# A change to a kernel

A Trainium2 kernel in raw Bass. Each change is traced through the code before it is run; then its result is given, and at the end why.

## The inputs

From the reference program:

~~~python
D_MODEL = 1024
BATCH = 1
SEQ = 256
DEPTH = 1
HEAD_DIM = 64
N_FOX_HEADS = D_MODEL // 128
N_DIFF_HEADS = D_MODEL // 256
DIFF_V_DIM = 2 * HEAD_DIM
FOX_WIDTH = N_FOX_HEADS * HEAD_DIM
DIFF_QK_WIDTH = N_DIFF_HEADS * 2 * HEAD_DIM
DIFF_WIDTH = N_DIFF_HEADS * DIFF_V_DIM
MIX_WIDTH = FOX_WIDTH + DIFF_WIDTH
FOX_Q0 = 0
FOX_K0 = FOX_Q0 + FOX_WIDTH
FOX_V0 = FOX_K0 + FOX_WIDTH
FOX_F0 = FOX_V0 + FOX_WIDTH
DIFF_Q0 = FOX_F0 + N_FOX_HEADS
DIFF_K0 = DIFF_Q0 + DIFF_QK_WIDTH
DIFF_V0 = DIFF_K0 + DIFF_QK_WIDTH
IN_WIDTH = DIFF_V0 + DIFF_WIDTH
BLOCK_Q = 128
NUM_BUCKETS = 32
MAX_DISTANCE = 128
N_EXPERTS = 32
TOP_K = 4
D_FF = D_MODEL
SWIGLU_ALPHA = 1.702
SWIGLU_LIMIT = 7.0
MOE_BLOCK = 256
PLE_DIM = 256
NORM_EPS = 1e-6
NEG_INF = -1e30
kernel_name = 'hybrid_fox_diffattn_moe_ple'
_drawn_inputs = setup_inputs
def setup_inputs(seed: int = 0) -> dict:
    key = jax.random.key(seed)
    ks = jax.random.split(key, 26)
    f32 = jnp.float32
    nrm = lambda k, shape, s: jax.random.normal(k, shape, f32) * s
    gain = lambda k, shape: 1.0 + 0.02 * jax.random.normal(k, shape, f32)
    return {
        'x': nrm(ks[0], (BATCH, SEQ, D_MODEL), 1.0),
        'p': nrm(ks[1], (DEPTH, BATCH, SEQ, PLE_DIM), 1.0),
        'rel_bias': nrm(ks[2], (NUM_BUCKETS, N_DIFF_HEADS), 0.3),
        'g_attn': gain(ks[3], (DEPTH, D_MODEL)),
        'w_in': nrm(ks[4], (DEPTH, D_MODEL, IN_WIDTH), D_MODEL ** -0.5),
        'b_f': 3.0 + 0.5 * jax.random.normal(ks[5], (DEPTH, N_FOX_HEADS), f32),
        'g_fox_q': gain(ks[6], (DEPTH, HEAD_DIM)),
        'g_fox_k': gain(ks[7], (DEPTH, HEAD_DIM)),
        'g_diff_q': gain(ks[8], (DEPTH, HEAD_DIM)),
        'g_diff_k': gain(ks[9], (DEPTH, HEAD_DIM)),
        'lambda_q1': nrm(ks[10], (DEPTH, HEAD_DIM), 0.1),
        'lambda_k1': nrm(ks[11], (DEPTH, HEAD_DIM), 0.1),
        'lambda_q2': nrm(ks[12], (DEPTH, HEAD_DIM), 0.1),
        'lambda_k2': nrm(ks[13], (DEPTH, HEAD_DIM), 0.1),
        'g_subln': gain(ks[14], (DEPTH, DIFF_V_DIM)),
        'w_out': nrm(ks[15], (DEPTH, MIX_WIDTH, D_MODEL), MIX_WIDTH ** -0.5),
        'g_mlp': gain(ks[16], (DEPTH, D_MODEL)),
        'w_router': nrm(ks[17], (DEPTH, D_MODEL, N_EXPERTS), D_MODEL ** -0.5),
        'b_router': nrm(ks[18], (DEPTH, N_EXPERTS), 0.01),
        'w1': nrm(ks[19], (DEPTH, N_EXPERTS, D_MODEL, 2 * D_FF), D_MODEL ** -0.5),
        'b1': nrm(ks[20], (DEPTH, N_EXPERTS, 2 * D_FF), 0.01),
        'w2': nrm(ks[21], (DEPTH, N_EXPERTS, D_FF, D_MODEL), D_FF ** -0.5),
        'b2': nrm(ks[22], (DEPTH, N_EXPERTS, D_MODEL), 0.01),
        'g_ple': gain(ks[23], (DEPTH, D_MODEL)),
        'w_ple_gate': nrm(ks[24], (DEPTH, D_MODEL, D_MODEL), D_MODEL ** -0.5),
        'w_ple_proj': nrm(ks[25], (DEPTH, PLE_DIM, D_MODEL), PLE_DIM ** -0.5),
    }
def setup_inputs(seed=0):
    import zlib
    import numpy as np
    out = dict(_drawn_inputs(seed))
    spreads = {}
    factors = {'g_fox_q': 5.014,
     'g_fox_k': 5.149,
     'lambda_q1': 6.816,
     'g_subln': 2.746,
     'b1': 8.0,
     'b2': 8.0,
     'g_ple': 200.0,
     'b_router': 2.892}
    for name, (base, spread) in spreads.items():
        noise = np.random.default_rng([zlib.crc32(name.encode()), seed]).standard_normal(out[name].shape)
        drawn = base * np.exp(spread * noise) if base else spread * noise
        out[name] = __import__('jax').numpy.asarray(drawn.astype(out[name].dtype))
    for name, factor in factors.items():
        out[name] = (out[name] * factor).astype(out[name].dtype)
    return out
~~~

## The kernel

This version passes the check below. Parts that the changes do not touch are left out, as marked.

~~~python
import numpy as np
import concourse.bass as bass
from concourse import mybir
from concourse.alu_op_type import AluOpType as ALU
from contextlib import ExitStack
F32 = mybir.dt.float32
I32 = mybir.dt.int32
U32 = mybir.dt.uint32
ACT = mybir.ActivationFunctionType
X = mybir.AxisListType.X
P = 128
T = 256
TT = T // P
D = 1024
KD = D // P
FOX_HEADS, DIFF_HEADS, HD, DV = 8, 4, 64, 128
AUG = HD + 2
FOX_F0 = 3 * FOX_HEADS * HD
GROUP = 512
GROUP_COL = [0, 512, 1024, FOX_F0 + 8, FOX_F0 + 520, FOX_F0 + 1032]
# ... lines 21 to 27 left out
BUCKETS, VROW = 32, 384
E = 32
TOPK = 4
SLOTS = 64
MORE = T // SLOTS - 1
EXTRA = T * TOPK // SLOTS
ITEMS = E + EXTRA
COLS = ITEMS + 2
RING = 12
CH = 2048
ORDER = ([("proj", 0), ("cum", 0)]
         + [s for u in range(1, 5) for s in (("proj", u), ("qkT", u - 1))]
         + [("proj", 5), ("sc", 0), ("sc", 1)]
         + [("proj", 6), ("pt", 0), ("pt", 1), ("sc", 2), ("sc", 3)]
         + [("proj", 7), ("qkT", 6), ("pv", 0), ("pv", 1), ("pt", 2), ("pt", 3), ("sc", 4), ("sc", 5)]
# ... lines 43 to 51 stand in the diff
    return bass.AP(ap.tensor, ap.offset, dims)
class Turns:
    def __init__(self, eng, sem):
        self.eng, self.sem, self.n, self.base = eng, sem, 0, 0
    def step(self, ins):
        ins.then_inc(self.sem, 1)
        self.n += 1
    def link(self, ins):
        self.step(ins)
        self.eng.wait_ge(self.sem, self.base + self.n)
def build(nc, a, out):
    with ExitStack() as ctx:
        def sb(name, shape, dt=F32):
            return ctx.enter_context(nc.sbuf_tensor(name, shape, dt))
        def sem(name):
            return ctx.enter_context(nc.semaphore(name))
        ring = sb("ring", [P, RING, CH])
        wide = sb("wide", [P, KD, D])
        hres = sb("hres", [P, TT, D])
        xn = sb("xn", [P, TT, D])
        aT = sb("aT", [P, KD, T])
        junk = aT[:, :, :].rearrange("p k t -> p (k t)").rearrange("p (h n) -> p h n", h=TT)
        ident = sb("ident", [P, P])
        upper = sb("upper", [P, P])
        ones = sb("ones", [P, P])
# ... lines 77 to 83 stand in the diff
            v = small[:, col[0]:col[0] + n]
            col[0] += n
            return v if len(shape) == 1 else v.rearrange("p (a b) -> p a b", a=shape[0])
        ssq, rstd, mhalf = cut(TT), cut(TT), cut(8)
        gains = cut(6)
        gq66, gk66, gq2, gk2, gsub, one = (gains[:, i:i + 1] for i in range(6))
        bf, z, zn, ze, logf = cut(8), cut(TT, 8), cut(TT, 8), cut(TT, 8), cut(TT, 8)
        cpos, cneg = cut(TT, 8), cut(TT, 8)
# ... lines 92 to 98 stand in the diff
            v = arena[:, off:off + n]
            if len(shape) == 2:
                v = v.rearrange("p (a b) -> p a b", a=shape[0])
            if len(shape) == 3:
                v = v.rearrange("p (a b c) -> p a b c", a=shape[0], b=shape[1])
            return v
        qkn = [at(0, 8, AUG), at(528, 8, AUG)]
        qkn_flat = [at(0, GROUP), at(528, GROUP)]
        fqT, fkT = at(1056, 8, T), at(3104, 8, T)
        vrow = at(1056, DIFF_HEADS, VROW)
        bucket = at(2592, VROW)
        relb = at(2976, DIFF_HEADS)
        lamv = at(2984, 4, HD)
        lamp = at(3240, 2, HD)
        grow = at(3368, P)
        dqT, dkT = at(5152, 4, T), at(6176, 4, T)
        fv, dv = at(7200, TT, GROUP), at(8224, TT, GROUP)
        t5 = at(9248, DIFF_HEADS, T)
        fmask = at(10272, T)
        S = [at(10528, VROW), at(10912, VROW)]
        PT = [at(11296, VROW), at(11680, VROW)]
        sq = at(12064, GROUP)
        b1r, b2r = at(1056, 2 * D), at(3104, D)
# ... lines 122 to 124 left out
        def take(*shape):
            v = at(o[0], *shape)
            o[0] += int(np.prod(shape))
            return v
# ... lines 129 to 131 left out
        outs = take(2, 512)
        Sel, SG, SGT = take(TT, 2 * SLOTS), take(TT, 3 * SLOTS), take(2, T)
        expert1 = take(2 * SLOTS)
# ... lines 135 to 146 stand in the diff
        ints = sb("ints", [1, EXTRA + 1], I32)
        Y = [ctx.enter_context(nc.psum_tensor(f"sum{i}", [P, 512], F32)) for i in range(4)]
        H = ctx.enter_context(nc.psum_tensor("hidden", [P, 1024], F32))
        GB = ctx.enter_context(nc.psum_tensor("tokens", [P, 512], F32))
        TB = ctx.enter_context(nc.psum_tensor("outputs", [P, 512], F32))
        B = Y + [H[:, 0:512], H[:, 512:1024], GB, TB]
        skew = nc.dram_tensor("skew", (P, DIFF_HEADS * VROW), F32, kind="Internal").ap()
        names = """consts_made mhalf_made gain_ones gain_scaled masked_bucket vec_loaded head_loaded wf_loaded router_loaded
            gcols_T gcols_ready vrow_T vrow_ready skew_stored t5_loaded
            sums_ready mean_ready pow_done xn_ready xT_done xT_ready
            f_done z_ready fe_ready logf_ready cum_done c_ready lam_ready lam_exp
# ... lines 158 to 164 stand in the diff
            dve_turn act_turn pool_turn""".split()
        s = {n: sem(n) for n in names}
        x_loaded = [sem(f"x_loaded{i}") for i in range(TT)]
# ... lines 168 to 173 left out
        def unit_free(eng, u):
            if u in QK_UNITS:
                eng.wait_ge(s["qk_scaled"], QK_UNITS.index(u) + 1)
            else:
                eng.wait_ge(s["v_copied"], V_UNITS.index(u) + 1)
        turned_after, n_turned = {}, 0
        for step, i in ORDER:
# ... lines 181 to 183 left out
        for step, i in ORDER:
# ... lines 185 to 236 left out
        def _(pool):
# ... lines 238 to 257 left out
            def power(src, dst):
                nonlocal k
                k += 1
                pool.wait_ge(s["mean_ready"], k)
# ... lines 262 to 302 stand in the diff
                              (gsub, "g_subln")):
                act.dma_start(dst, a[name].rearrange("a p -> p a")).then_inc(s["head_loaded"], 16)
            for i, name in enumerate(("lambda_q1", "lambda_k1", "lambda_q2", "lambda_k2")):
                act.dma_start(lamv[:, i, :], bass.AP(a[name].tensor, a[name].offset,
                                                     [[0, P], [1, HD]])).then_inc(s["head_loaded"], 16)
            act.dma_start(wr[:, :, :], rows(a["w_router"][0])).then_inc(s["router_loaded"], 16)
            act.wait_ge(s["vrow_T"], 1)
# ... lines 310 to 321 stand in the diff
            tn.link(c.activation(ze, zn, ACT.Exp))
            c.activation(ze, ze, ACT.Ln, bias=one).then_inc(s["fe_ready"], 1)
            def tr_copy(j, dst, src, scale):
# ... lines 325 to 331 stand in the diff
                if step == "proj":
# ... lines 333 to 363 left out
                elif step == "pv" and i >= 8:
                    act.wait_ge(s["pv_done"], i + 1)
# ... lines 366 to 372 stand in the diff
                        tr_copy(j, aT[:, 4 * i:4 * i + 4, tt * P:(tt + 1) * P],
# ... lines 374 to 387 stand in the diff
                for i in range(2):
                    act.wait_ge(s["glu_ready"], 2 * p + (i + 1))
                    c.activation(sig, glu, ACT.Sigmoid, scale=ALPHA).then_inc(s["sig_ready"], 1)
                    if i == 0:
                        act.wait_ge(s["sgt_done"], p + 1)
                        c.copy(SGT.rearrange("p a t -> p (a t)"), GB[:, :]).then_inc(s["sgt_taken"], 1)
                    act.wait_ge(s["hT_done"], 2 * p + (i + 1))
                    c.copy(hT.rearrange("p k c -> p (k c)"), TB[:, :]).then_inc(s["hT_taken"], 1)
# ... lines 396 to 404 stand in the diff
        @block.tensor
        def _(pe):
            mm, tr = nc.tensor.matmul, nc.tensor.transpose
            pe.wait_ge(s["consts_made"], 2)
            pe.wait_ge(s["vec_loaded"], 16 * 5)
            tr(B[0][:, 0:3 * KD], grow[0:3 * KD, :], ident[0:3 * KD, 0:3 * KD]).then_inc(s["gcols_T"], 1)
            pe.wait_ge(s["masked_bucket"], 1)
            for h in range(DIFF_HEADS):
# ... lines 413 to 428 stand in the diff
                for k in range(KD):
                    ins = mm(B[6][:, 8 * tt:8 * tt + 8], aT[:, k, tt * P:(tt + 1) * P], wf[:, k, :],
# ... lines 431 to 433 left out
            def bank_turn():
# ... lines 435 to 440 stand in the diff
                    if i == 0:
                        pe.wait_ge(s["gcols_ready"], 1)
# ... lines 443 to 496 left out
                elif step == "pv":
# ... lines 498 to 506 left out
                        pe.wait_ge(s["v_copied"], 2 if i < 8 else 4)
# ... lines 508 to 513 stand in the diff
                        bank = bank_turn()
                        for b in range(4):
                            ins = tr(bank[:, b * P:(b + 1) * P], xn[:, tt, (4 * i + b) * P:(4 * i + b + 1) * P],
# ... lines 517 to 569 stand in the diff
                        ins = mm(GB[:, k * P:(k + 1) * P], xn[:, tt, (4 * b + k) * P:(4 * b + k + 1) * P],
                                 Sel[:, tt, :], start=(k == 0 and tt == 0), stop=(tt == 1), skip_group_check=True)
                ins.then_inc(s["gath_done"], 1)
            def combine():
                for q in range(4):
                    tt, half = q // 2, q % 2
# ... lines 576 to 586 stand in the diff
                for i in range(2):
# ... lines 588 to 650 left out
            for q in range(4):
                tt, half = q // 2, q % 2
                for k in range(2):
# ... lines 654 to 660 stand in the diff
                pe.wait_ge(s["xT_ready"], 8 + max(q + 1, 2 * tt + 2))
# ... lines 662 to 666 left out
        def _(dve):
            v = nc.vector
# ... lines 669 to 677 stand in the diff
                n_pow += 1
# ... lines 679 to 699 stand in the diff
                dve.wait_ge(s["head_loaded"], 16 * 11)
                tn.link(v.tensor_tensor(lamp, lamv[:, 0:4:2, :], lamv[:, 1:4:2, :], ALU.mult))
                v.tensor_reduce(lam[:, 0:2], lamp, X, ALU.add).then_inc(s["lam_ready"], 1)
# ... lines 703 to 709 stand in the diff
            dve.wait_ge(s["f_done"], 1)
# ... lines 711 to 723 left out
            for step, i in ORDER:
# ... lines 725 to 743 left out
                elif step == "sc":
                    w, bank = S[i % 2], B[2 + i % 2]
                    dve.wait_ge(s["sc_done"], i + 1)
                    if 2 <= i < 10:
                        dve.wait_ge(s["turned"], turned_after["pt", i - 2])
                    elif i >= 10:
                        dve.wait_ge(s["turned"], turned_after["pt", i // 2 + 3])
                    if i == 0:
                        dve.wait_ge(s["consts_made"], 3)
                    if i == 8:
                        dve.wait_ge(s["t5_loaded"], 16)
                    bias = fmask if i < 8 else t5[:, (i - 8) // 2, :]
                    v.tensor_tensor(w[:, 0:P], bank[:, 0:P], bias[:, P:T], ALU.add)
                    v.tensor_tensor(w[:, P:VROW], bank[:, P:VROW], bias, ALU.add).then_inc(s["sc_masked"], 1)
# ... lines 758 to 761 left out
                elif step == "pt" and i < 8:
                    dve.wait_ge(s["exp_done"], 2 * i + 2)
                    tn.link(v.reciprocal(rsum[:, i % 2, :], esum[:, i % 2, :]))
# ... lines 765 to 773 stand in the diff
                                           in1=S[0][:, P:VROW], op0=ALU.mult,
                                           op1=ALU.add).then_inc(s["comb_ready"], 1)
                    dve.wait_ge(s["comb_ready"], i - 7)
                elif step == "pv":
                    bank, n = B[6 + i % 2], HD if i < 8 else DV
                    if i < 8:
                        dve.wait_ge(s["pv_done"], i + 1)
                        r, c0 = rsum[:, i % 2, :], i * HD
                    else:
# ... lines 783 to 853 stand in the diff
            def four(t, n):
# ... lines 855 to 862 left out
            def bias_of(i):
                v.tensor_copy(expert1.rearrange("p (i c) -> p i c", i=2),
                              spread(Eall[:, bass.ds(i, 2)], 2, SLOTS)).then_inc(s["expert_ready"], 1)
            def take_tokens(b):
# ... lines 867 to 881 stand in the diff
            with dve.Fori(0, pairs) as p:
# ... lines 883 to 903 left out
            for q in range(4):
                tt, half = q // 2, q % 2
                h = hres[:, tt, half * 512:(half + 1) * 512]
                v.tensor_tensor(h, Y[q][:, :], h, ALU.add).then_inc(s["y_taken"], 1)
            def embedding():
# ... lines 909 to 915 stand in the diff
# ... lines 916 to 925 left out
    table = np.zeros((BUCKETS + 1, VROW), np.float32)
# ... lines 927 to 935 left out
        table[bucket, n] = 1.0
# ... lines 937 to 950 left out
~~~

## The check

Each version is built for the chip and then run in the instruction-level simulator with its race detector on. The run must end, and the outputs must be finite and agree with the reference within bounds. A version can fail by a data race, a semaphore race, a deadlock, NaN or inf, wrong values, a read of memory that it has not written, or a refusal by the build. The simulator fills memory that was never written with NaN and refuses most reads of bytes that still belong to an earlier tile.

## Change 1, to the kernel above

~~~diff
--- before.py
+++ after.py
@@ -43,9 +43,10 @@
          + [("proj", 8), ("qkT", 7), ("pv", 2), ("pv", 3), ("pt", 4), ("pt", 5), ("sc", 6), ("sc", 7)]
          + [("proj", 9), ("qkT", 8), ("pv", 4), ("pv", 5), ("pt", 6), ("pt", 7)]
          + [("proj", 10), ("qkT", 9), ("pv", 6), ("pv", 7), ("sc", 8), ("sc", 9)]
-         + [("proj", 11), ("pt", 8), ("sc", 10), ("sc", 11)]
-         + [("mix", 0), ("pt", 9), ("sc", 12), ("sc", 13), ("pv", 8), ("pt", 10), ("sc", 14), ("sc", 15), ("pv", 9),
-            ("pt", 11), ("pv", 10), ("pv", 11), ("mix", 1)])
+         + [("proj", 11), ("pt", 8), ("sc", 10), ("sc", 11), ("mix", 0), ("out", 0)]
+         + [("pv", 8), ("pt", 9), ("sc", 12), ("sc", 13), ("out", 1)]
+         + [("pv", 9), ("pt", 10), ("sc", 14), ("sc", 15), ("out", 2)]
+         + [("pv", 10), ("pt", 11), ("out", 3), ("pv", 11), ("mix", 1)])
 def spread(ap, axis, n):
     dims = [list(d) for d in ap.ap]
     dims.insert(axis, [0, n])
@@ -77,7 +78,7 @@
         gcols = sb("gcols", [P, 3 * KD])
         wf = sb("wf", [P, KD, FOX_HEADS])
         wr = sb("wr", [P, KD, E])
-        small = sb("small", [P, 224])
+        small = sb("small", [P, 226])
         col = [0]
         def cut(*shape):
             n = int(np.prod(shape))
@@ -92,7 +93,7 @@
         ms, qr = cut(8), cut(8)
         lam, zlow = cut(6), cut(TT, 8)
         nmax, esum, rsum, nl = cut(2, 2), cut(2, 2), cut(2, 2), cut(2)
-        dms, dr = cut(2), cut(2)
+        dms, dr, dr2 = cut(2), cut(2), cut(2)
         arena = sb("arena", [P, 12576])
         def at(off, *shape):
             n = int(np.prod(shape))
@@ -135,12 +136,13 @@
         P1i, Gi = take(TT, COLS), take(TT, COLS)
         iota1, iotae, iota16, iotap = take(SLOTS), take(E), take(EXTRA), take(1)
         lg, mx8, idxf, e4, es = take(TT, E), take(TT, 8), take(TT, 8), take(TT, 4), take(TT)
-        M, G, P1 = take(TT, E), take(TT, E), take(TT, E)
+        M = take(TT, E)
         oh, ohg = at(4128, TT, 4, E), at(4384, TT, 4, E)
         P1T, GT = at(0, T), at(256, T)
         cnt, extra, offs, over = at(512, 1), at(513, 1), at(514, MORE), at(518, MORE)
-        Er, Eall, Bneg = at(522, MORE, EXTRA), at(570, COLS), at(620, COLS)
+        Er, Eall, Bneg = at(522, MORE, EXTRA), at(570, COLS), at(620, EXTRA + 2)
         nv0 = at(670, TT)
+        mid_junk = at(5152, TT, D)
         brow = at(672, E)
         assert o[0] <= 12576, o[0]
         idx8 = sb("idx8", [P, TT, 8], U32)
@@ -158,7 +160,8 @@
             proj_done sq_ready qk_scaled v_copied qk_ready turned turned_copied
             sc_done sc_masked sc_max exp_done comb_ready pt_done pt_copied pv_done pv_taken dsum_ready
             mixT_done mixT_copied wout_loaded out_done res_ready
-            router_pe router_dve router_act tables_ready b_loaded b_used
+            logits_done top_ready mask_ready gate_exp ranks_done extra_ready byexpert_T byexpert_ready offs_done
+            items_ready tables_done tables_ready iotas_made b_loaded b_used
             b1_cleared chunk_used sel_ready sg_ready expert_ready gath_done gath_taken glu_ready sig_ready
             hid_ready hT_done hT_taken out_taken sgt_done sgt_taken comb_done
             gate_loaded tail_loaded y_taken pT_done pT_ready pp_done gate_done sigmoid_ready gated y_final stored
@@ -262,41 +265,48 @@
                 g.tensor_tensor(dst, src, mhalf[:, 0:src.shape[1]], ALU.pow).then_inc(s["pow_done"], 1)
             for pair in pows["norm"]:
                 power(*pair)
-            pool.wait_ge(s["skew_stored"], 16)
             n = DIFF_HEADS * VROW
             back = bass.AP(skew.tensor, skew.offset + P - 1, [[n - 1, P], [VROW, DIFF_HEADS], [1, T]])
-            pool.dma_start(t5, back).then_inc(s["t5_loaded"], 16)
             for step, i in ORDER:
+                if (step, i) == ("proj", 6):
+                    pool.wait_ge(s["skew_stored"], 16)
+                    pool.dma_start(t5, back).then_inc(s["t5_loaded"], 16)
                 if step == "proj" and i in QK_UNITS:
                     power(*pows["qk"][0])
                 if step == "pv" and i >= 8:
                     power(*pows["sub"][0])
-            pool.wait_ge(s["sc_done"], 8)
-            pool.wait_ge(s["pv_done"], 8)
+            pool.wait_ge(s["pv_done"], 12)
+            pool.wait_ge(s["sc_masked"], 16)
+            g.iota(iota1, [[1, SLOTS]], base=1, channel_multiplier=0,
+                   allow_small_or_imprecise_dtypes=True).then_inc(s["iotas_made"], 1)
+            g.iota(iotae, [[1, E]], base=0, channel_multiplier=0,
+                   allow_small_or_imprecise_dtypes=True).then_inc(s["iotas_made"], 1)
+            g.iota(iota16, [[1, EXTRA]], base=0, channel_multiplier=0,
+                   allow_small_or_imprecise_dtypes=True).then_inc(s["iotas_made"], 1)
+            g.iota(iotap, [[0, 1]], base=0, channel_multiplier=1,
+                   allow_small_or_imprecise_dtypes=True).then_inc(s["iotas_made"], 1)
             g.memset(b1r, 0.0).then_inc(s["b1_cleared"], 1)
             for pair in pows["norm"]:
                 power(*pair)
-            g.iota(iota1, [[1, SLOTS]], base=1, channel_multiplier=0,
-                   allow_small_or_imprecise_dtypes=True).then_inc(s["consts_made"], 1)
-            g.iota(iotae, [[1, E]], base=0, channel_multiplier=0,
-                   allow_small_or_imprecise_dtypes=True).then_inc(s["consts_made"], 1)
-            g.iota(iota16, [[1, EXTRA]], base=0, channel_multiplier=0,
-                   allow_small_or_imprecise_dtypes=True).then_inc(s["consts_made"], 1)
-            g.iota(iotap, [[0, 1]], base=0, channel_multiplier=1,
-                   allow_small_or_imprecise_dtypes=True).then_inc(s["consts_made"], 1)
             for pair in pows["norm"]:
                 power(*pair)
         @block.scalar
         def _(act):
             c = nc.scalar
             tn = Turns(act, s["act_turn"])
+            act.dma_start(bucket[0:BUCKETS + 1, :], a["buckets"]).then_inc(s["vec_loaded"], 16)
+            act.dma_start(relb[0:BUCKETS, :], a["rel_bias"]).then_inc(s["vec_loaded"], 16)
             for i, name in enumerate(("g_attn", "g_mlp", "g_ple")):
                 act.dma_start(grow[i * KD:(i + 1) * KD, :],
                               a[name][0].rearrange("(k p) -> k p", p=P)).then_inc(s["vec_loaded"], 16)
-            act.dma_start(relb[0:BUCKETS, :], a["rel_bias"]).then_inc(s["vec_loaded"], 16)
-            act.dma_start(bucket[0:BUCKETS + 1, :], a["buckets"]).then_inc(s["vec_loaded"], 16)
             act.dma_start(wf[:, :, :], rows(w_in[:, FOX_F0:FOX_F0 + 8])).then_inc(s["wf_loaded"], 16)
             act.dma_start(bf, bass.AP(a["b_f"].tensor, a["b_f"].offset, [[0, P], [1, 8]])).then_inc(s["wf_loaded"], 16)
+            def sums(tt, scratch):
+                c.activation(scratch[:, tt, :], hres[:, tt, :], ACT.Square,
+                             accum_out=ssq[:, tt:tt + 1]).then_inc(s["sums_ready"], 1)
+            for tt in range(TT):
+                act.wait_ge(x_loaded[tt], 16)
+                sums(tt, junk)
             act.wait_ge(s["gain_ones"], 1)
             for dst, name in ((gq66[0:HD], "g_fox_q"), (gk66[0:HD], "g_fox_k"), (gq2[0:HD], "g_diff_q"),
                               (gq2[HD:P], "g_diff_q"), (gk2[0:HD], "g_diff_k"), (gk2[HD:P], "g_diff_k"),
@@ -310,12 +320,6 @@
             for h in range(DIFF_HEADS):
                 ins = c.copy(vrow[:, h, :], B[2 + h][:, 0:VROW])
             ins.then_inc(s["vrow_ready"], 1)
-            def sums(first):
-                for tt in range(TT):
-                    first(tt)
-                    c.activation(junk[:, tt, :], hres[:, tt, :], ACT.Square,
-                                 accum_out=ssq[:, tt:tt + 1]).then_inc(s["sums_ready"], 1)
-            sums(lambda tt: act.wait_ge(x_loaded[tt], 16))
             act.wait_ge(s["lam_ready"], 1)
             c.activation(lam[:, 2:4], lam[:, 0:2], ACT.Exp).then_inc(s["lam_exp"], 1)
             act.wait_ge(s["z_ready"], 1)
@@ -325,7 +329,6 @@
                 act.wait_ge(s["turned"], j + 1)
                 c.activation(dst, src, ACT.Copy if isinstance(scale, float) else ACT.Identity,
                              scale=scale).then_inc(s["turned_copied"], 1)
-            act.wait_ge(s["head_loaded"], 16 * 11)
             act.wait_ge(s["gain_scaled"], 1)
             j = 0
             for step, i in ORDER:
@@ -366,7 +369,7 @@
                     act.wait_ge(s["pow_done"], powers_before[step, i])
                     for b in range(TT):
                         ins = c.activation(sq[:, b * DV:(b + 1) * DV], B[6 + i % 2][:, b * DV:(b + 1) * DV],
-                                           ACT.Square, accum_out=dms[:, b:b + 1])
+                                           ACT.Square, scale=rsum[:, 0, b:b + 1], accum_out=dms[:, b:b + 1])
                         ins.then_inc(s["dsum_ready"], 1)
                 elif step == "mix":
                     for tt in range(TT):
@@ -374,14 +377,12 @@
                                 TRB[j % 2][:, :].rearrange("p (h t) -> p h t", h=4), gsub if i else 1.0)
                         j += 1
             act.dma_start(brow[0:1, :], a["b_router"]).then_inc(s["router_loaded"], 16)
-            def after_out(tt):
+            for tt in range(TT):
                 act.wait_ge(s["res_ready"], 2 * tt + 2)
-                act.wait_ge(s["out_done"], 4)
-            sums(after_out)
-            act.wait_ge(s["router_dve"], 1)
-            for tt in range(TT):
+                sums(tt, mid_junk)
+                act.wait_ge(s["top_ready"], tt + 1)
                 c.activation(e4[:, tt, :], mx8[:, tt, 0:TOPK], ACT.Exp, bias=nv0[:, tt:tt + 1],
-                             accum_out=es[:, tt:tt + 1]).then_inc(s["router_act"], 1)
+                             accum_out=es[:, tt:tt + 1]).then_inc(s["gate_exp"], 1)
             act.wait_ge(s["tables_ready"], 1)
             n = act.value_load(ints[0:1, EXTRA:EXTRA + 1], min_val=0, max_val=EXTRA)
             with act.Fori(0, (n + 1) // 2 + E // 2) as p:
@@ -396,9 +397,9 @@
                     act.wait_ge(s["chunk_used"], 2 * RING * p + (i + 1) * RING)
                     c.copy(outs[0:SLOTS, i, :], TB[0:SLOTS, :])
                     c.copy(outs[SLOTS:P, 1 - i, :], TB[SLOTS:P, :]).then_inc(s["out_taken"], 1)
-            def after_moe(tt):
+            for tt in range(TT):
                 act.wait_ge(s["y_taken"], 2 * tt + 2)
-            sums(after_moe)
+                sums(tt, junk)
             for q in range(4):
                 act.wait_ge(s["gate_done"], q + 1)
                 c.activation(ring[:, q, 0:512], Y[q][:, :], ACT.Sigmoid).then_inc(s["sigmoid_ready"], 1)
@@ -413,16 +414,16 @@
                 ins = mm(B[2 + h][:, 0:VROW], spread(relb[0:BUCKETS + 1, h], 1, P), bucket[0:BUCKETS + 1, :],
                          start=True, stop=True)
             ins.then_inc(s["vrow_T"], 1)
-            def turn_x(k, banks, first):
-                for tt in range(TT):
-                    pe.wait_ge(s["xn_ready"], TT * k + tt + 1)
-                    for b in range(2):
-                        first(2 * tt + b)
-                        for j in range(4):
-                            ins = tr(banks[2 * tt + b][:, j * P:(j + 1) * P],
-                                     xn[:, tt, (4 * b + j) * P:(4 * b + j + 1) * P], ident[:, :])
-                        ins.then_inc(s["xT_done"], 1)
-            turn_x(0, B[2:6], lambda q: pe.wait_ge(s["vrow_ready"], 1))
+            def turn_x(k, tt, banks):
+                pe.wait_ge(s["xn_ready"], TT * k + tt + 1)
+                for b in range(2):
+                    for m in range(4):
+                        ins = tr(banks[2 * tt + b][:, m * P:(m + 1) * P],
+                                 xn[:, tt, (4 * b + m) * P:(4 * b + m + 1) * P], ident[:, :])
+                    ins.then_inc(s["xT_done"], 1)
+            pe.wait_ge(s["vrow_ready"], 1)
+            for tt in range(TT):
+                turn_x(0, tt, B[2:6])
             pe.wait_ge(s["wf_loaded"], 32)
             for tt in range(TT):
                 pe.wait_ge(s["xT_ready"], 2 * tt + 2)
@@ -435,6 +436,13 @@
                 if j >= 2:
                     pe.wait_ge(s["turned_copied"], j - 1)
                 return TRB[j % 2]
+            def project(q, part):
+                tt, half = q // 2, q % 2
+                for k in range(4 * part, 4 * part + 4):
+                    ins = mm(B[q][:, :], aT[:, k, tt * P:(tt + 1) * P], wide[:, k, half * 512:(half + 1) * 512],
+                             start=(k == 0), stop=(k == KD - 1))
+                if part:
+                    ins.then_inc(s["out_done"], 1)
             for step, i in ORDER:
                 if step == "proj":
                     g, tt = i // 2, i % 2
@@ -508,6 +516,15 @@
                     mm(bank[:, 0:n], w[:, 0:P], v[0], start=True, stop=True)
                     mm(bank[:, n:2 * n], w[:, P:T], v[0], start=True, stop=False)
                     mm(bank[:, n:2 * n], w[:, T:VROW], v[1], start=False, stop=True).then_inc(s["pv_done"], 1)
+                elif step == "out":
+                    if i == 0:
+                        pe.wait_ge(s["wout_loaded"], 16)
+                        pe.wait_ge(s["turned_copied"], turned_after["mix", 0])
+                    if i < 2:
+                        unit_free(pe, 10 + i)
+                    else:
+                        pe.wait_ge(s["sc_masked"], 13 + i)
+                    project(i, 0)
                 elif step == "mix":
                     pe.wait_ge(s["pv_taken"], 12 if i else 8)
                     for tt in range(TT):
@@ -517,53 +534,29 @@
                                      ident[:, :])
                         ins.then_inc(s["turned"], 1)
                         j += 1
-            pe.wait_ge(s["wout_loaded"], 16)
-            pe.wait_ge(s["turned_copied"], j)
-            for q, bank in enumerate((B[0], B[1], B[2], B[3])):
-                tt, half = q // 2, q % 2
-                for k in range(KD):
-                    ins = mm(bank[:, :], aT[:, k, tt * P:(tt + 1) * P], wide[:, k, half * 512:(half + 1) * 512],
-                             start=(k == 0), stop=(k == KD - 1))
-                ins.then_inc(s["out_done"], 1)
-            turn_x(1, B[4:8], lambda q: None)
-            pe.wait_ge(s["router_loaded"], 32)
-            pe.wait_ge(s["res_ready"], 4)
-            for tt in range(TT):
+            def router(tt):
                 pe.wait_ge(s["xT_ready"], 4 + 2 * tt + 2)
                 for k in range(KD):
-                    mm(B[0][:, tt * E:(tt + 1) * E], aT[:, k, tt * P:(tt + 1) * P], wr[:, k, :],
-                       start=(k == 0), stop=False)
-                ins = mm(B[0][:, tt * E:(tt + 1) * E], ones[0:1, :], brow[0:1, :], start=False, stop=True)
-            ins.then_inc(s["router_pe"], 1)
-            pe.wait_ge(s["router_dve"], 2)
-            mm(B[1][:, 0:E], upper[:, :], M[:, 0, :], start=True, stop=True)
-            mm(B[1][:, E:2 * E], ones[:, :], M[:, 0, :], start=True, stop=False)
-            mm(B[1][:, E:2 * E], upper[:, :], M[:, 1, :], start=False, stop=True)
-            mm(B[1][0:E, 2 * E:2 * E + 1], M[:, 0, :], ones[:, 0:1], start=True, stop=False)
-            mm(B[1][0:E, 2 * E:2 * E + 1], M[:, 1, :], ones[:, 0:1], start=False, stop=True) \
-                .then_inc(s["router_pe"], 1)
-            pe.wait_ge(s["router_dve"], 3)
-            for q, src in enumerate((P1, G)):
-                for tt in range(TT):
-                    ins = tr(B[2][0:E, q * T + tt * P:q * T + (tt + 1) * P], src[:, tt, :], ident[:, :])
-            ins.then_inc(s["router_pe"], 1)
-            mm(B[3][0:E, 0:1], upper[0:E, 0:E], extra[0:E, :], start=True, stop=True)
-            mm(B[3][0:1, 1:2], ones[0:E, 0:1], extra[0:E, :], start=True, stop=True).then_inc(s["router_pe"], 1)
-            pe.wait_ge(s["router_dve"], 4)
-            for tt in range(TT):
-                mm(B[4][:, tt * COLS:(tt + 1) * COLS], P1T[0:E, tt * P:(tt + 1) * P], Eall[0:E, :],
-                   start=True, stop=False)
-                mm(B[4][:, tt * COLS:(tt + 1) * COLS], ones[0:E, :], Bneg[0:E, :], start=False, stop=True)
-                mm(B[4][:, (TT + tt) * COLS:(TT + tt + 1) * COLS], GT[0:E, tt * P:(tt + 1) * P], Eall[0:E, :],
-                   start=True, stop=True)
-            mm(B[5][0:1, 0:EXTRA], iotap[0:E, :], Eall[0:E, E:ITEMS], start=True, stop=True) \
-                .then_inc(s["router_pe"], 1)
-            pe.wait_ge(s["b_loaded"], 32)
-            for q in range(4):
-                tt, half = q // 2, q % 2
-                ins = mm(Y[q][:, :], GT[0:E, tt * P:(tt + 1) * P], b2r[0:E, half * 512:(half + 1) * 512],
-                         start=True, stop=False, skip_group_check=True)
-            ins.then_inc(s["b_used"], 1)
+                    mm(B[tt][:, 0:E], aT[:, k, tt * P:(tt + 1) * P], wr[:, k, :], start=(k == 0), stop=False)
+                mm(B[tt][:, 0:E], ones[0:1, :], brow[0:1, :], start=False, stop=True).then_inc(s["logits_done"], 1)
+            pe.wait_ge(s["turned_copied"], j)
+            project(0, 1)
+            project(1, 1)
+            project(2, 1)
+            turn_x(1, 0, B[4:8])
+            project(3, 1)
+            pe.wait_ge(s["router_loaded"], 32)
+            pe.wait_ge(s["res_ready"], 2)
+            router(0)
+            turn_x(1, 1, B[4:8])
+            router(1)
+            pe.wait_ge(s["mask_ready"], 2)
+            mm(B[2][:, 0:E], upper[:, :], M[:, 0, :], start=True, stop=True)
+            mm(B[2][:, E:2 * E], ones[:, :], M[:, 0, :], start=True, stop=False)
+            mm(B[2][:, E:2 * E], upper[:, :], M[:, 1, :], start=False, stop=True)
+            mm(B[2][0:E, 2 * E:2 * E + 1], M[:, 0, :], ones[:, 0:1], start=True, stop=False)
+            mm(B[2][0:E, 2 * E:2 * E + 1], M[:, 1, :], ones[:, 0:1], start=False, stop=True) \
+                .then_inc(s["ranks_done"], 1)
             def gather(b):
                 for k in range(4):
                     for tt in range(TT):
@@ -576,11 +569,35 @@
                     ins = mm(Y[q][:, :], SGT[:, half, tt * P:(tt + 1) * P], outs[:, half, :],
                              start=False, stop=False, skip_group_check=True)
                 ins.then_inc(s["comb_done"], 1)
-            pe.wait_ge(s["tables_ready"], 1)
             pe.wait_ge(s["sel_ready"], 1)
             gather(0)
+            for q, table in enumerate((P1i, Gi)):
+                for tt in range(TT):
+                    ins = tr(B[4][0:E, q * T + tt * P:q * T + (tt + 1) * P], table[:, tt, 0:E], ident[:, :])
+            ins.then_inc(s["byexpert_T"], 1)
+            pe.wait_ge(s["extra_ready"], 1)
+            mm(B[5][0:E, 0:1], upper[0:E, 0:E], extra[0:E, :], start=True, stop=True)
+            mm(B[5][0:1, 1:2], ones[0:E, 0:1], extra[0:E, :], start=True, stop=True).then_inc(s["offs_done"], 1)
             pe.wait_ge(s["gath_taken"], 1)
             gather(1)
+            pe.wait_ge(s["b_loaded"], 32)
+            pe.wait_ge(s["byexpert_ready"], 1)
+            for q in range(4):
+                tt, half = q // 2, q % 2
+                ins = mm(Y[q][:, :], GT[0:E, tt * P:(tt + 1) * P], b2r[0:E, half * 512:(half + 1) * 512],
+                         start=True, stop=False, skip_group_check=True)
+            ins.then_inc(s["b_used"], 1)
+            pe.wait_ge(s["items_ready"], 1)
+            w = EXTRA + 2
+            for tt in range(TT):
+                mm(TB[:, tt * w:(tt + 1) * w], P1T[0:E, tt * P:(tt + 1) * P], Eall[0:E, E:COLS],
+                   start=True, stop=False)
+                mm(TB[:, tt * w:(tt + 1) * w], ones[0:E, :], Bneg[0:E, :], start=False, stop=True)
+                mm(TB[:, (TT + tt) * w:(TT + tt + 1) * w], GT[0:E, tt * P:(tt + 1) * P], Eall[0:E, E:COLS],
+                   start=True, stop=True)
+            mm(TB[0:1, 4 * w:4 * w + EXTRA], iotap[0:E, :], Eall[0:E, E:ITEMS], start=True, stop=True) \
+                .then_inc(s["tables_done"], 1)
+            pe.wait_ge(s["tables_ready"], 1)
             n = pe.value_load(ints[0:1, EXTRA:EXTRA + 1], min_val=0, max_val=EXTRA)
             pairs = (n + 1) // 2 + E // 2
             with pe.Fori(0, pairs) as p:
@@ -654,7 +671,8 @@
                     ins = mm(B[4 + q][:, :], pT[:, k, tt * P:(tt + 1) * P], wp[:, k, half * 512:(half + 1) * 512],
                              start=(k == 0), stop=(k == 1))
             ins.then_inc(s["pp_done"], 1)
-            turn_x(2, Y, lambda q: pe.wait_ge(s["y_taken"], q + 1))
+            for tt in range(TT):
+                turn_x(2, tt, Y)
             pe.wait_ge(s["gate_loaded"], 16)
             for q in range(4):
                 tt, half = q // 2, q % 2
@@ -669,9 +687,6 @@
             tn = Turns(dve, s["dve_turn"])
             v.memset(gains, 1.0).then_inc(s["gain_ones"], 1)
             v.memset(relb[BUCKETS:BUCKETS + 1, :], NEG).then_inc(s["masked_bucket"], 1)
-            dve.wait_ge(s["gcols_T"], 1)
-            v.tensor_copy(gcols[:, :], B[0][:, 0:3 * KD]).then_inc(s["gcols_ready"], 1)
-            dve.wait_ge(s["gcols_ready"], 1)
             n_pow = 0
             def request(ins):
                 nonlocal n_pow
@@ -679,21 +694,17 @@
                 ins.then_inc(s["mean_ready"], 1)
             def mean(dst, src, n):
                 request(v.tensor_scalar(dst, src, 1.0 / n, EPS, ALU.mult, ALU.add))
-            def norm(k, banks, between):
-                for tt in range(TT):
-                    dve.wait_ge(s["sums_ready"], TT * k + tt + 1)
-                    mean(ssq[:, tt:tt + 1], ssq[:, tt:tt + 1], D)
-                first = n_pow - TT
-                for tt in range(TT):
-                    dve.wait_ge(s["pow_done"], first + tt + 1)
-                    v.tensor_scalar(xn[:, tt, :], hres[:, tt, :], rstd[:, tt:tt + 1], None,
-                                    ALU.mult).then_inc(s["xn_ready"], 1)
-                between()
-                for q in range(4):
-                    tt, b = q // 2, q % 2
-                    dve.wait_ge(s["xT_done"], 4 * k + q + 1)
+            def norm_rows(k, tt):
+                dve.wait_ge(s["sums_ready"], TT * k + tt + 1)
+                mean(ssq[:, tt:tt + 1], ssq[:, tt:tt + 1], D)
+                dve.wait_ge(s["pow_done"], n_pow)
+                v.tensor_scalar(xn[:, tt, :], hres[:, tt, :], rstd[:, tt:tt + 1], None,
+                                ALU.mult).then_inc(s["xn_ready"], 1)
+            def norm_cols(k, tt, banks):
+                for b in range(2):
+                    dve.wait_ge(s["xT_done"], 4 * k + 2 * tt + b + 1)
                     v.tensor_tensor(aT[:, 4 * b:4 * b + 4, tt * P:(tt + 1) * P],
-                                    banks[q][:, :].rearrange("p (k t) -> p k t", k=4),
+                                    banks[2 * tt + b][:, :].rearrange("p (k t) -> p k t", k=4),
                                     spread(gcols[:, KD * k + 4 * b:KD * k + 4 * b + 4], 2, P),
                                     ALU.mult).then_inc(s["xT_ready"], 1)
             def head_constants():
@@ -703,7 +714,14 @@
                 v.tensor_scalar(gq66[0:HD], gq66[0:HD], HD ** -0.5, None, ALU.mult)
                 v.tensor_scalar(gq2, gq2, HD ** -0.5, None, ALU.mult)
                 v.tensor_scalar(gsub, gsub, 1.0 - LAM_INIT, None, ALU.mult).then_inc(s["gain_scaled"], 1)
-            norm(0, B[2:6], head_constants)
+            for tt in range(TT):
+                norm_rows(0, tt)
+            dve.wait_ge(s["gcols_T"], 1)
+            v.tensor_copy(gcols[:, :], B[0][:, 0:3 * KD]).then_inc(s["gcols_ready"], 1)
+            dve.wait_ge(s["gcols_ready"], 1)
+            for tt in range(TT):
+                norm_cols(0, tt, B[2:6])
+            head_constants()
             dve.wait_ge(s["lam_exp"], 1)
             tn.link(v.tensor_tensor(lam[:, 4:5], lam[:, 3:4], lam[:, 2:3], ALU.subtract))
             tn.link(v.tensor_scalar(lam[:, 5:6], lam[:, 4:5], -LAM_INIT, None, ALU.add))
@@ -765,9 +783,8 @@
                 elif step == "pt":
                     dve.wait_ge(s["exp_done"], 4 * (i - 8) + 20)
                     tn.link(v.reciprocal(rsum, esum))
-                    v.tensor_scalar(nl, rsum[:, 1, :], lam[:, 5:6], None, ALU.mult)
-                    v.tensor_scalar(S[0][:, 0:P], S[0][:, 0:P], rsum[:, 0, 0:1], None, ALU.mult)
-                    tn.link(v.tensor_scalar(S[0][:, P:VROW], S[0][:, P:VROW], rsum[:, 0, 1:2], None, ALU.mult))
+                    tn.link(v.scalar_tensor_tensor(out=nl, in0=rsum[:, 1, :], scalar=lam[:, 5:6], in1=esum[:, 0, :],
+                                                   op0=ALU.mult, op1=ALU.mult))
                     v.scalar_tensor_tensor(out=S[0][:, 0:P], in0=S[1][:, 0:P], scalar=nl[:, 0:1],
                                            in1=S[0][:, 0:P], op0=ALU.mult, op1=ALU.add)
                     v.scalar_tensor_tensor(out=S[0][:, P:VROW], in0=S[1][:, P:VROW], scalar=nl[:, 1:2],
@@ -783,71 +800,55 @@
                         dve.wait_ge(s["dsum_ready"], 2 * (i - 8) + 2)
                         mean(dms, dms, DV)
                         dve.wait_ge(s["pow_done"], n_pow)
-                        r, c0 = dr, 512 + (i - 8) * DV
+                        tn.link(v.tensor_tensor(dr2, dr, rsum[:, 0, :], ALU.mult))
+                        r, c0 = dr2, 512 + (i - 8) * DV
                     v.tensor_tensor(xn[:, :, c0:c0 + n], bank[:, 0:2 * n].rearrange("p (t d) -> p t d", t=TT),
                                     spread(r, 2, n), ALU.mult).then_inc(s["pv_taken"], 1)
                     dve.wait_ge(s["pv_taken"], i + 1)
-            for q in range(4):
+            def residual(q):
                 tt, half = q // 2, q % 2
                 dve.wait_ge(s["out_done"], q + 1)
                 h = hres[:, tt, half * 512:(half + 1) * 512]
                 v.tensor_tensor(h, B[q][:, :], h, ALU.add).then_inc(s["res_ready"], 1)
-            norm(1, B[4:8], lambda: None)
-            dve.wait_ge(s["router_pe"], 1)
-            tn.link(v.tensor_copy(lg, B[0][:, 0:TT * E].rearrange("p (t e) -> p t e", t=TT)))
-            for tt in range(TT):
-                ins = v.max(mx8[:, tt, :], lg[:, tt, :])
-            tn.link(ins)
-            v.tensor_scalar(nv0, mx8[:, :, 0], -1.0, None, ALU.mult).then_inc(s["router_dve"], 1)
-            for tt in range(TT):
-                ins = v.max_index(idx8[:, tt, :], mx8[:, tt, :], lg[:, tt, :])
-            tn.link(ins)
-            tn.link(v.tensor_copy(idxf, idx8[:, :, :]))
-            dve.wait_ge(s["consts_made"], 7)
-            tn.link(v.tensor_tensor(oh, spread(spread(iotae, 1, TOPK), 1, TT), spread(idxf[:, :, 0:TOPK], 3, E),
-                                    ALU.is_equal))
-            v.tensor_reduce(M, oh.rearrange("p t j e -> p t e j"), X, ALU.add).then_inc(s["router_dve"], 1)
-            dve.wait_ge(s["router_act"], TT)
-            tn.link(v.reciprocal(es, es))
-            tn.link(v.tensor_tensor(e4, e4, spread(es, 2, TOPK), ALU.mult))
-            tn.link(v.tensor_tensor(ohg, oh, spread(e4, 3, E), ALU.mult))
-            v.tensor_reduce(G, ohg.rearrange("p t j e -> p t e j"), X, ALU.add)
-            dve.wait_ge(s["router_pe"], 2)
-            dve.wait_ge(s["router_dve"], 2)
-            v.tensor_tensor(P1, B[1][:, 0:TT * E].rearrange("p (t e) -> p t e", t=TT), M, ALU.mult)
-            tn.link(v.tensor_copy(cnt[0:E], B[1][0:E, 2 * E:2 * E + 1]))
-            for r in range(MORE):
-                ins = v.tensor_scalar(over[0:E, r:r + 1], cnt[0:E], float(SLOTS * (r + 1)), None, ALU.is_gt)
-            tn.link(ins)
-            v.tensor_reduce(extra[0:E], over[0:E], X, ALU.add).then_inc(s["router_dve"], 1)
+            def top(tt):
+                lgt, m8 = lg[:, tt, :], mx8[:, tt, :]
+                dve.wait_ge(s["logits_done"], tt + 1)
+                tn.link(v.tensor_copy(lgt, B[tt][:, 0:E]))
+                tn.link(v.max(m8, lgt))
+                v.tensor_scalar(nv0[:, tt:tt + 1], m8[:, 0:1], -1.0, None, ALU.mult).then_inc(s["top_ready"], 1)
+                tn.link(v.max_index(idx8[:, tt, :], m8, lgt))
+                tn.link(v.tensor_copy(idxf[:, tt, :], idx8[:, tt, :]))
+                o4 = oh[:, tt]
+                tn.link(v.tensor_tensor(o4, spread(iotae, 1, TOPK), spread(idxf[:, tt, 0:TOPK], 2, E),
+                                        ALU.is_equal))
+                v.tensor_reduce(M[:, tt, :], o4.rearrange("p j e -> p e j"), X, ALU.add).then_inc(s["mask_ready"], 1)
+            def gates(tt):
+                dve.wait_ge(s["gate_exp"], tt + 1)
+                tn.link(v.reciprocal(es[:, tt:tt + 1], es[:, tt:tt + 1]))
+                tn.link(v.tensor_scalar(e4[:, tt, :], e4[:, tt, :], es[:, tt:tt + 1], None, ALU.mult))
+                tn.link(v.tensor_tensor(ohg[:, tt], oh[:, tt], spread(e4[:, tt, :], 2, E), ALU.mult))
+                v.tensor_reduce(Gi[:, tt, 0:E], ohg[:, tt].rearrange("p j e -> p e j"), X, ALU.add)
+            residual(0)
+            residual(1)
+            norm_rows(1, 0)
+            residual(2)
+            norm_cols(1, 0, B[4:8])
+            residual(3)
+            norm_rows(1, 1)
+            dve.wait_ge(s["iotas_made"], 4)
+            top(0)
+            norm_cols(1, 1, B[4:8])
+            gates(0)
             v.memset(Eall, 0.0)
             tn.link(v.memset(Bneg[0:E], 0.0))
             v.tensor_copy(Eall[0:E, 0:E], ident[0:E, 0:E])
-            dve.wait_ge(s["router_dve"], 3)
-            dve.wait_ge(s["router_pe"], 4)
-            v.tensor_copy(arena[0:E, 0:2 * T], B[2][0:E, :])
-            v.tensor_copy(ints[0:1, EXTRA:EXTRA + 1], B[3][0:1, 1:2])
-            tn.link(v.tensor_tensor(offs[0:E, 0:1], B[3][0:E, 0:1], extra[0:E], ALU.subtract))
-            for r in range(1, MORE):
-                ins = v.tensor_scalar(offs[0:E, r:r + 1], offs[0:E, 0:1], float(r), None, ALU.add)
-            tn.link(ins)
-            for r in range(MORE):
-                ins = v.tensor_scalar(Er[0:E, r, :], iota16[0:E], offs[0:E, r:r + 1], over[0:E, r:r + 1],
-                                      ALU.is_equal, ALU.mult)
-            tn.link(ins)
-            tail, base = Eall[0:E, E:ITEMS], Bneg[0:E, E:ITEMS]
-            for r in range(MORE):
-                tn.link(v.tensor_tensor(tail, tail, Er[0:E, r, :], ALU.add))
-                ins = v.scalar_tensor_tensor(out=base, in0=Er[0:E, r, :], scalar=-float(SLOTS * (r + 1)), in1=base,
-                                             op0=ALU.mult, op1=ALU.add)
-                if r < MORE - 1:
-                    tn.link(ins)
-            ins.then_inc(s["router_dve"], 1)
-            dve.wait_ge(s["router_pe"], 5)
-            v.tensor_copy(P1i, B[4][:, 0:TT * COLS].rearrange("p (t i) -> p t i", t=TT))
-            v.tensor_copy(Gi, B[4][:, TT * COLS:2 * TT * COLS].rearrange("p (t i) -> p t i", t=TT))
-            v.tensor_copy(ints[0:1, 0:EXTRA], B[5][0:1, 0:EXTRA]).then_inc(s["tables_ready"], 1)
-            dve.wait_ge(s["tables_ready"], 1)
+            v.memset(outs, 0.0).then_inc(s["out_taken"], 2)
+            v.memset(SGT, 0.0).then_inc(s["sgt_taken"], 1)
+            top(1)
+            gates(1)
+            dve.wait_ge(s["ranks_done"], 1)
+            dve.wait_ge(s["mask_ready"], 2)
+            tn.link(v.tensor_tensor(P1i[:, :, 0:E], B[2][:, 0:TT * E].rearrange("p (t e) -> p t e", t=TT), M, ALU.mult))
             def of_pair(table, i):
                 cols = table[:, :, bass.ds(i, 2)]
                 return spread(cols, 3, SLOTS)
@@ -867,15 +868,46 @@
                 v.tensor_tensor(xsel[:, 4 * b:4 * b + 4, :], GB[:, :].rearrange("p (k c) -> p k c", k=4),
                                 spread(gcols[:, KD + 4 * b:KD + 4 * b + 4], 2, P),
                                 ALU.mult).then_inc(s["gath_taken"], 1)
-            v.memset(outs, 0.0).then_inc(s["out_taken"], 2)
-            v.memset(SGT, 0.0).then_inc(s["sgt_taken"], 1)
             select(0)
+            tn.link(v.tensor_copy(cnt[0:E], B[2][0:E, 2 * E:2 * E + 1]))
+            for r in range(MORE):
+                ins = v.tensor_scalar(over[0:E, r:r + 1], cnt[0:E], float(SLOTS * (r + 1)), None, ALU.is_gt)
+            tn.link(ins)
+            v.tensor_reduce(extra[0:E], over[0:E], X, ALU.add).then_inc(s["extra_ready"], 1)
+            dve.wait_ge(s["gath_done"], 1)
+            take_tokens(0)
+            dve.wait_ge(s["byexpert_T"], 1)
+            v.tensor_copy(arena[0:E, 0:2 * T], B[4][0:E, :]).then_inc(s["byexpert_ready"], 1)
             dve.wait_ge(s["sel_ready"], 1)
             weigh(0)
             bias_of(0)
-            for b in range(2):
-                dve.wait_ge(s["gath_done"], b + 1)
-                take_tokens(b)
+            dve.wait_ge(s["gath_done"], 2)
+            take_tokens(1)
+            dve.wait_ge(s["extra_ready"], 1)
+            dve.wait_ge(s["offs_done"], 1)
+            v.tensor_copy(ints[0:1, EXTRA:EXTRA + 1], B[5][0:1, 1:2])
+            tn.link(v.tensor_tensor(offs[0:E, 0:1], B[5][0:E, 0:1], extra[0:E], ALU.subtract))
+            for r in range(1, MORE):
+                ins = v.tensor_scalar(offs[0:E, r:r + 1], offs[0:E, 0:1], float(r), None, ALU.add)
+            tn.link(ins)
+            for r in range(MORE):
+                ins = v.tensor_scalar(Er[0:E, r, :], iota16[0:E], offs[0:E, r:r + 1], over[0:E, r:r + 1],
+                                      ALU.is_equal, ALU.mult)
+            tn.link(ins)
+            tail, base = Eall[0:E, E:ITEMS], Bneg[0:E, 0:EXTRA]
+            for r in range(MORE):
+                v.tensor_tensor(tail, tail, Er[0:E, r, :], ALU.add)
+                ins = v.scalar_tensor_tensor(out=base, in0=Er[0:E, r, :], scalar=-float(SLOTS * (r + 1)), in1=base,
+                                             op0=ALU.mult, op1=ALU.add)
+                if r < MORE - 1:
+                    tn.link(ins)
+            ins.then_inc(s["items_ready"], 1)
+            dve.wait_ge(s["tables_done"], 1)
+            w = EXTRA + 2
+            v.tensor_copy(P1i[:, :, E:COLS], TB[:, 0:TT * w].rearrange("p (t i) -> p t i", t=TT))
+            v.tensor_copy(Gi[:, :, E:COLS], TB[:, TT * w:2 * TT * w].rearrange("p (t i) -> p t i", t=TT))
+            v.tensor_copy(ints[0:1, 0:EXTRA], TB[0:1, 4 * w:4 * w + EXTRA]).then_inc(s["tables_ready"], 1)
+            dve.wait_ge(s["tables_ready"], 1)
             n = dve.value_load(ints[0:1, EXTRA:EXTRA + 1], min_val=0, max_val=EXTRA)
             pairs = (n + 1) // 2 + E // 2
             before, per = tn.n, 4
@@ -909,7 +941,10 @@
                 dve.wait_ge(s["pT_done"], 1)
                 v.tensor_copy(pT, GB[:, :].rearrange("p (k t) -> p k t", k=2)).then_inc(s["pT_ready"], 1)
             embedding()
-            norm(2, Y, lambda: None)
+            for tt in range(TT):
+                norm_rows(2, tt)
+            for tt in range(TT):
+                norm_cols(2, tt, Y)
             dve.wait_ge(s["pp_done"], 1)
             for q in range(4):
                 tt, half = q // 2, q % 2
~~~

### Trace

1. Hunks in order.
   - ORDER: `("out", q)` steps are added, and `pv 8..11` are interleaved.
   - `small` goes from 224 to 226 and `dr2` is cut.
   - Arena: `G` and `P1` go, `mid_junk = at(5152, TT, D)` is new, and `Bneg` shrinks to EXTRA + 2.
   - Semaphores: `router_pe/dve/act` are split into `logits_done`, `top_ready`, `mask_ready`, `gate_exp`, `ranks_done` and others.
   - Pool: the `t5` DMA moves to `proj 6`; the iotas move ahead of the norm powers and signal `iotas_made`.
   - Activation queue: DMA order, early `sums`, Square with `scale=rsum`, and a merged loop of `sums` and gate exponentials.
   - PE: `turn_x` per tt, `project(q, part)`, `router(tt)`, later tables in TB.
   - Vector queue: `norm` is split into `norm_rows` and `norm_cols`; `nl` is fused; the router is split into `top` and `gates`; the table work comes later.

2. ORDER, with unnormalised combination. `nl` becomes rsum1 · lam5 · esum0, so S0 + nl·S1 is esum0 times the old value. Square takes `scale=rsum[:, 0, b:b + 1]`, and `dr2 = dr * rsum[:, 0, :]` restores the factor on output. Can `pt 9` overwrite `rsum` while the activation queue reads it for `pv 8`? The vector queue's `pv 8` waits for `dsum_ready` 2 before it reaches `pt 9`, so the reads are finished. `dr2` is linked before use. `small` grows by exactly the two columns of `dr2`.

3. The split projection. `out 0` and `out 1` reuse B[0] and B[1] after `unit_free(pe, 10 + i)`. `out 2` waits for `sc_masked` 15, the last read of B[2] (by `sc 14`); `out 3` waits for 16, the last of B[3] (by `sc 15`). Part 0 reads k = 0..3, which `mix 0` fills. The four open accumulation groups lie in four different banks, and part 1 has start false, so each adds to its own partial sum; the Trainium skill says that first_mm clears bits only in its own bank and quadrants. The values of `turned_after["mix", 0]` and the issuer of the `w_out` load are in left-out lines.

4. Trips through the new order. For `pv 8`, PE raises `pv_done` 9, the activation queue squares and raises `dsum_ready` 2, the vector queue sends the mean, Pool raises `pow_done`. Nothing there needs PE's later `pt 9`. At `sc 12` the vector queue waits for `turned_after["pt", 9]`, and `pt 9` precedes it on PE. At the last, `pv 11` precedes `mix 1`, which waits for `pv_taken` 12. These steps advance.

5. Pool. `t5` is loaded before `sc 8` waits for it, and `skew_stored` follows early work. The iotas now run after `pv_done` 12 and `sc_masked` 16. Their offsets depend on the left-out start of `take`, so which old buffers they cover cannot be formed from printed lines.

6. Middle normalisation, counts. Layer k = 0 leaves `sums_ready` at 2, `xn_ready` at 2, `xT_done` and `xT_ready` at 4. The vector queue then runs `residual(0)`, `residual(1)`, giving `res_ready` 2. The activation queue's loop at tt = 0 passes `res_ready` 2, issues `sums(0, mid_junk)`, and `sums_ready` becomes 3. The vector queue's `norm_rows(1, 0)` waits for 2·1 + 0 + 1 = 3 and passes; `xn_ready` is 3.

7. PE after `project(2, 1)` does `turn_x(1, 0, B[4:8])`, which waits for `xn_ready` 3: met. `xT_done` reaches 6, and `project(3, 1)` gives `out_done` 4. The vector queue takes `residual(2)`, `norm_cols(1, 0)` with `xT_done` 5 and 6, and `residual(3)`, giving `res_ready` 4. PE's `router(0)` waits for `xT_ready` 6, which is met, and raises `logits_done` 1. Everything is live so far.

8. Does the second row block's sum arrive? The vector queue is now at `norm_rows(1, 1)`, whose first line is `dve.wait_ge(s["sums_ready"], TT * k + tt + 1)`, that is 4. The only increments of `sums_ready` in the printed code are in `sums`. The fourth belongs to the activation queue's tt = 1 trip.
   In the merged loop, tt = 0 issues `sums(tt, mid_junk)` and then `act.wait_ge(s["top_ready"], tt + 1)`, that is `top_ready` 1, before the tt = 1 trip can begin. `top_ready` is raised only in `top(tt)`. The vector queue's program reads `norm_rows(1, 1)`, then `dve.wait_ge(s["iotas_made"], 4)`, then `top(0)`.
   So the activation queue needs `top(0)` before `sums(1)`, and the vector queue needs `sums(1)` before `top(0)`. Each wait stands in one engine's own stream, which does not pass a wait to take later work.

9. Could the count be met otherwise? The start of the kernel gives 2 and tt = 0 gives the third; the final `sums(tt, junk)` calls come after this loop. `sums_ready` stays at 3 and `top_ready` at 0. In the old code `sums(after_out)` ran both tt before `act.wait_ge(s["router_dve"], 1)`, so both sums were out before any wait on routing. Merging the two loops removed that order. `logits_done` 1 being present does not help, since `top(0)` lies behind the blocked wait.

10. The rest stops too: PE passes `router(0)` and waits in `turn_x(1, 1)` for `xn_ready` 4, which the vector queue never raises; Pool waits for `mean_ready` of the request in `norm_rows(1, 1)`. No engine can break the circle.

11. Remaining places, briefly. `P1i[:, :, 0:E]` is linked before `select(0)`. `Bneg` has 18 columns, matching w = 18; the TB tables end at column 88. Dropping the link on the `tail` add still leaves the next trip behind a link on the later instruction of the same strict FIFO queue. `mid_junk` is finished before `take_tokens` could write, had the kernel advanced.

12. Weighing. The circle of step 8 follows from printed lines and constants, with no dependence on timing, on every schedule. The unseen placements of step 5 could at most add a possible race. The forecast is that the run stops with the activation queue at `top_ready` 1 and the vector queue at `sums_ready` 4.

Verdict before the run: it deadlocks (chance of passing: 2 in 100).

### Result

The version failed with a data race.

~~~text
RaceCondition: Single-core race (core 0)
WRITE(arena) without proper synchronization with prior op READ(arena) that updates skew_stored to 16, but this WRITE only waited on skew_stored >= 0. The prior op is SDMA packets on SWDGE queue 0 (qPoolDynamic) engines 0,1,2,3,4,5,6,7,8,9,10,11,12,13,14,15 (#0 on engine 0).
Prior Instruction I-373 :  PL DMACopy wait:S[vrow_ready]>=1 out=[dt.float32@skew_set:[[1536, 128], [1, 1536]]] in=[dt.float32@arena_set+1056:[[12576, 128], [1, 1536]]] queue=qPoolDynamic mode=Copy oob_is_err=True cce_op=AluOpType.bypass single_packet=False ant_dge_precooked=False  update:S[skew_stored]+=16
Current Instruction I-464 : ACT Activation wait:S[turned]>=1 out=[dt.float32@arena_set+1056:[[12576, 66], [256, 4], [1, 128]]] in=[dt.float32@hidden_set:[[1024, 66], [1, 512]], 0, dt.float32@small_set+12:[[226, 66], [1, 1]], 0] func=ActivationFunctionType.Identity  update:S[turned_copied]++1
~~~

## Trying a fix

The message names the skew store, I-373, reading 1536 columns of `arena` from 1056, which is `vrow`. I-464, an Activation copy, writes `fqT`, also at 1056, having waited on no `skew_stored`. The old Pool queue waited for 16 before serving any `qk` power, so the first `qkT` copy likely inherited the wait through the scaled rows. Change 1 moved that wait to `proj 6`, while `qkT 0` follows `proj 1`. The repair must order the store's read before the first overwrite. A wait before the activation queue's ORDER loop does so directly and leaves the `t5` load late.

Separately, step 8's circle remains: `top_ready` 1 stands before the second `sums`, while `norm_rows(1, 1)` needs `sums_ready` 4 before `top(0)`. Issuing both sums before either gate wait opens it.

~~~diff
--- before.py
+++ after.py
@@ -331,4 +331,5 @@
                              scale=scale).then_inc(s["turned_copied"], 1)
             act.wait_ge(s["gain_scaled"], 1)
+            act.wait_ge(s["skew_stored"], 16)
             j = 0
             for step, i in ORDER:
@@ -381,4 +382,5 @@
                 act.wait_ge(s["res_ready"], 2 * tt + 2)
                 sums(tt, mid_junk)
+            for tt in range(TT):
                 act.wait_ge(s["top_ready"], tt + 1)
                 c.activation(e4[:, tt, :], mx8[:, tt, 0:TOPK], ACT.Exp, bias=nv0[:, tt:tt + 1],
~~~

The activation queue cannot write `fqT` until the store has finished reading `vrow`. The store needs only `vrow_ready`, raised earlier on that queue, so the new wait should be met. In the middle, `res_ready` 4 precedes `norm_rows(1, 1)`, so `sums_ready` 4 arrives and `top(0)` follows. No count changes. The remaining risk lies in later code that the first stop hid, above all the unseen arena offsets under `mid_junk` and the early iotas. Chance of passing: 80 in 100.

The patched version passed the check.

The run confirms that the two edits together pass; neither was run alone, and the patched version was not run on a chip. The patch cures the fault and keeps the late `t5` load. It orders more than the race needs: the activation queue's whole ORDER loop waits for the store, though the conflict begins at its first write to `fqT`. A wait just before that copy, or Pool's wait ahead of its own ORDER loop, would also serve. That the old order came through `qk` rows rests on left-out lines, as the try's "likely" says, and so does the claim that Pool's wait would serve.

## Why change 1 failed

The rule that decides the race: the DMA page of the Trainium skill says that only the full 16 shows that a DMA has finished. The wait for `vrow_ready` orders only the start of the store's read. Before the change, Pool's early wait, most likely carried through `pow_done` and `turned`, protected the bytes. On a chip nothing orders the pair either, so a late read would put wrong values in `skew` and thus `t5`; how often is not run.

The circle's rule: an engine does not pass a wait, so a wait must not stand ahead of the work that its own signal depends on. The old code protected this by issuing both row blocks' sums before any wait on routing.

The trace in hindsight. Step 5 fell short at "`t5` is loaded before `sc 8` waits for it, and `skew_stored` follows early work." That does not settle whether the wait may move. It checked only the consumer of `t5` and never asked what else the moved wait had held back. The arena list prints `fqT, fkT = at(1056, 8, T), ...` and `vrow = at(1056, DIFF_HEADS, VROW)`, and the diff shows the wait leaving its place before `power(*pows["qk"][0])`. Listing both would have shown that `fqT` lies on `vrow` and that no printed wait on `skew_stored` still stands before its first write. The offsets that step 5 could not form are those of the iotas, which do depend on left-out lines; these two are printed.

Steps 8 and 9 found a second fault, and it agrees with the printed lines. No run showed it; the patched version does not have it, since its second edit splits the merged loop. The race is met earlier, at the first turned copy, so step 12 named the wrong failure as the first one, and its allowance for a race looked only at the unseen placements.

To carry over. When a wait on a DMA's completion is moved later in one engine's stream, list every instruction that used to follow it, also through other semaphores, and check whether any writes bytes that the DMA may still be reading, or touches bytes that it may still be writing, under whatever name.
